# A change to a kernel

A Trainium2 kernel in raw Bass. Each change is traced through the code before it is run; then its result is given, and at the end why.

## The inputs

From the reference program:

~~~python
D_MODEL = 1024
BATCH = 1
SEQ = 1024
DEPTH = 1
DEC_BATCH = 8
DEC_SEQ = 16
PAST_LEN = 128
CHUNK = 64
MIX_WIDTH = D_MODEL
RMS_EPS = 1e-6
R_HEAD_DIM = 64
R_WIDTH = MIX_WIDTH // 2
R_HEADS = R_WIDTH // R_HEAD_DIM
R_DECAY_LORA = 64
R_AAA_LORA = 64
R_GATE_LORA = 160
P_RWKV = 3 * R_WIDTH + R_DECAY_LORA + R_AAA_LORA + R_GATE_LORA
R_SPLITS = (R_WIDTH, 2 * R_WIDTH, 3 * R_WIDTH, 3 * R_WIDTH + R_DECAY_LORA,
            3 * R_WIDTH + R_DECAY_LORA + R_AAA_LORA)
LN_X_EPS = 64e-5
L2_EPS = 1e-12
A_HEAD_DIM = 64
A_WIDTH = MIX_WIDTH - R_WIDTH
A_HEADS = A_WIDTH // A_HEAD_DIM
A_KV_HEADS = 2
A_GROUP = A_HEADS // A_KV_HEADS
A_KV_WIDTH = A_KV_HEADS * A_HEAD_DIM
A_SCALE = A_HEAD_DIM ** -0.5
WINDOW = 128
W_CHUNKS = WINDOW // CHUNK
BAND = (W_CHUNKS + 1) * CHUNK
P_TOTAL = P_RWKV + A_WIDTH + 2 * A_KV_WIDTH
PEER_HEADS = 8
PEER_QDIM = 256
PEER_HALF = PEER_QDIM // 2
N_KEYS = 128
N_EXPERTS = N_KEYS * N_KEYS
PEER_TOPK = 16
PEER_BLOCK = 256
~~~

The reference program's inputs, by name, type and shape:

~~~text
x_prompt: float32 [1, 1024, 1024]
x_sample: float32 [8, 16, 1024]
state_rwkv_shift: float32 [1, 8, 1, 1824]
state_rwkv_wkv: float32 [1, 8, 8, 64, 64]
cache_swa_k: float32 [1, 8, 128, 2, 64]
cache_swa_v: float32 [1, 8, 128, 2, 64]
norm_mix_g: float32 [1, 1024]
w_in: float32 [1, 1024, 2592]
rwkv_mu: float32 [1, 1824]
rwkv_w0: float32 [1, 512]
rwkv_w2: float32 [1, 64, 512]
rwkv_a0: float32 [1, 512]
rwkv_a2: float32 [1, 64, 512]
rwkv_g2: float32 [1, 160, 512]
rwkv_k_k: float32 [1, 512]
rwkv_k_a: float32 [1, 512]
rwkv_r_k: float32 [1, 8, 64]
rwkv_ln_w: float32 [1, 512]
rwkv_ln_b: float32 [1, 512]
attn_sinks: float32 [1, 8]
attn_out_g: float32 [1, 512]
w_out: float32 [1, 1024, 1024]
norm_ffn_g: float32 [1, 1024]
peer_w_q: float32 [1, 1024, 2048]
peer_key1: float32 [1, 128, 128]
peer_key2: float32 [1, 128, 128]
peer_down: float32 [1, 16384, 1024]
peer_up: float32 [1, 16384, 1024]
norm_final_g: float32 [1024]
~~~

## The kernel

This version passes the check below. Parts that the changes do not touch are left out, as marked.

~~~python
import math
from contextlib import ExitStack
import numpy as np
import concourse.bass as bass
from concourse import mybir
F32 = mybir.dt.float32
U32 = mybir.dt.uint32
ALU = mybir.AluOpType
ACT = mybir.ActivationFunctionType
AX = mybir.AxisListType
P = 128
D = 1024
SEQ = 1024
SAMPLES, STEPS = 8, 16
TOKENS = SEQ + SAMPLES * STEPS
TILES = TOKENS // P
PROMPT_TILES = SEQ // P
HEADS, HD = 8, 64
RW = HEADS * HD
LORA = 64
GLORA = 160
# ... lines 22 to 25 left out
PAIRS = HEADS // 2
# ... lines 27 to 33 left out
TOPK = 16
SLOTS = 8 * TOPK
TRI_I, TRI_X, TRI_S, IND, MASK2, MASKN, RC_COLS = 0, 128, 256, 384, 392, 648, 776
RKC, LNW, LNB, OUTG, SINK = 0, RW, 2 * RW, 3 * RW, 4 * RW
# ... lines 38 to 45 stand in the diff
    def __init__(self, ctx, nc, name, per=1, first=None):
        self.sem, self.per, self.first = ctx.enter_context(nc.semaphore(name)), per, first or per
    def due(self, t, k):
        return k if isinstance(t, int) and t == 0 else t * self.per + (self.first - self.per + k)
    def of(self, t):
# ... lines 51 to 64 left out
def row(vec):
    return vec.rearrange("(a n) -> a n", a=1)
def project(nc, A, C):
    with ExitStack() as ctx:
        def sb(name, shape, dt=F32):
            return ctx.enter_context(nc.sbuf_tensor("pj_" + name, shape, dt))
# ... lines 71 to 74 left out
        ident = sb("ident_a", [P, P])
# ... lines 76 to 103 left out
            sp.dma_start(ident[:, :], A["ident"]).then_inc(const_loaded.sem, 16)
# ... lines 105 to 192 left out
        def _(pe):
# ... lines 194 to 229 left out
            products(TILES - 2, 1, TILES // 2 - 1)
# ... lines 231 to 253 stand in the diff
    for last, slots, on_vector in STAGES:
        for m in range(first, last + 1):
            upto.append(round(done + slots * (m - first + 1) / (last - first + 1)))
            share[m] = on_vector
        first, done = last + 1, done + slots
# ... lines 259 to 266 left out
SLOTS_UPTO, ON_VECTOR = stage_tables()
HALF = SLOTS // 2
ON_PE = [s for s in range(SLOTS) if s not in ON_VECTOR]
class Experts:
    def __init__(self, *work, first, last):
        self.work, self.first, self.last, self.mark, self.done = work, first, last, BEGIN - 1, [0] * len(work)
    def upto(self, mark, table=SLOTS_UPTO):
        while self.mark < mark:
            self.mark += 1
            if self.mark == BEGIN:
                self.first()
            for n, (run, lag) in enumerate(self.work):
                end = table[max(0, min(self.mark - lag, len(table) - 1))]
                if end > self.done[n]:
                    run(range(self.done[n], end))
                    self.done[n] = end
# ... lines 283 to 292 left out
        self.ahead, self.experts, self.mark = ahead, experts, 0
    def upto(self, mark):
        while self.mark < mark:
            self.mark += 1
            if self.ahead and self.mark < BEGIN:
                self.ahead.upto(MARKS + self.mark)
            if self.ahead and self.mark == BEGIN:
                self.ahead.finish()
            self.experts.upto(self.mark)
class Alone:
    def upto(self, mark):
        pass
def constants(nc, ctx):
    sb = lambda name, shape: ctx.enter_context(nc.sbuf_tensor("cn_" + name, shape, F32))
    return {
        "ident": sb("ident", [P, P]),
        "ident2": sb("ident2", [P, HD]),
        "rc": sb("rc", [P, RC_COLS]),
        "bc": sb("bc", [P, BC_COLS]),
        "w2a2": sb("w2a2", [P, 2 * RW]),
# ... lines 313 to 321 stand in the diff
             (C["w2a2"][0:LORA, 0:RW], A["w2"]), (C["w2a2"][LORA:P, RW:], A["a2"]),
             (C["g2a"][:, :], A["g2"][0:P, :]), (C["g2b"][0:GLORA - P, :], A["g2"][P:GLORA, :]),
# ... lines 324 to 357 stand in the diff
        bk = sb("bk", [P, 2, RW])
        arT = sb("arT", [P, PAIRS, 2 * P])
        bkT = sb("bkT", [P, 2, PAIRS, P])
# ... lines 361 to 367 stand in the diff
        expert = sb("expert", [P, SLOTS], U32)
        stat = sb("stat", [P, 4])
        def part(buf, at, shape):
            names = "abcd"[:len(buf.shape) - 1]
            flat = buf[tuple([slice(None)] * len(buf.shape))]
            if len(buf.shape) > 2:
                flat = flat.rearrange(f"p {' '.join(names)} -> p ({' '.join(names)})")
            n = math.prod(shape)
            flat = flat[:, at:at + n]
            if len(shape) == 2:
                flat = flat.rearrange("p (a b) -> p a b", b=shape[1])
            if len(shape) == 3:
                flat = flat.rearrange("p (a b c) -> p a b c", b=shape[1], c=shape[2])
            return flat
# ... lines 382 to 384 left out
        X = part(p_cur, 0, (HEADS, P))
        rpT = part(p_cur, HEADS * P, (PAIRS, P))
# ... lines 387 to 393 stand in the diff
        aT = part(arT, 0, (KC, P))
        wring = [part(buf, at, (D,)) for buf, at in ((ex, 0), (ex, D), (fac, 0), (fac, D), (p_cur, 0), (xs, 0))]
# ... lines 396 to 403 left out
        ps = ctx.enter_context(nc.psum_tensor("mx_ps", [P, 8, 512], F32))
        bank = lambda n: ps[:, n, :]
# ... lines 406 to 408 left out
        GB = (0, 1, 4, 5)
# ... lines 410 to 413 left out
        tile_end = flag("mix_tile_end", 3, 4)
# ... lines 415 to 421 left out
        xs_ready = flag("xs_ready")
# ... lines 423 to 432 stand in the diff
        kk_norm = flag("kk_norm")
        factors = flag("factors", 5)
# ... lines 435 to 452 left out
        gh_out = flag("gh_out", 4, SAMPLES)
        g_ready = flag("g_ready", 4, SAMPLES)
# ... lines 455 to 461 stand in the diff
        gn_std = flag("gn_std")
        y_done = flag("y_done")
# ... lines 464 to 494 left out
        sexp = flag("sexp")
# ... lines 496 to 502 stand in the diff
        coefs = flag("coefs", SLOTS)
        diags = flag("diags", len(ON_PE))
        pe_used = flag("pe_used", len(ON_PE))
        dve_used = flag("dve_used", len(ON_VECTOR))
        ssq2_ready = flag("ssq2_ready")
# ... lines 508 to 513 stand in the diff
            sample = m["sample"]
# ... lines 515 to 518 left out
            for dst, name in ((mu, "mu"), (kac, "k_a")):
                sp.dma_start(dst, row(A[name]).to_broadcast([P, A[name].shape[0]])).then_inc(vec_in.sem, 16)
            if sample:
                sp.wait_ge(prev_in.sem, prev_in.due(t, 16))
                sp.dma_start(xs[0:P:STEPS, :], A["state_shift"]).then_inc(prev_fix.sem, 16)
                for b in range(SAMPLES):
                    sp.dma_start(m["kv"][:, b, 0:P], A["cache_k"][b]).then_inc(kv_in2.sem, 16)
# ... lines 526 to 535 stand in the diff
                             .rearrange("(n p) c -> p n c", p=P)).then_inc(kv_in.sem, 16)
                sp.dma_start(m["amask"][:, :], A["mask_prompt"][bass.ds(src, P), :]).then_inc(mask_in.sem, 16)
        def mix_scalar(act, t, m, slots):
            sample, nk, width = m["sample"], m["nk"], m["width"]
            blocks = lambda ap, n: ap.rearrange("p (a n) -> p a n", n=n)
            if not sample:
                act.wait_ge(tile_end.sem, tile_end.due(t, 0))
# ... lines 543 to 554 left out
            act.wait_ge(kk_ss.sem, kk_ss.due(t, 1))
# ... lines 556 to 563 stand in the diff
            act.activation(ex[:, 2, :], bank(5), ACT.Exp, scale=-1.0).then_inc(exps_ready.sem, 1)
            act.activation(ex[:, 0, :], bank(5), ACT.Exp).then_inc(exps_ready.sem, 1)
            act.activation(ex[:, 3, :], bank(0), ACT.Exp).then_inc(exps_ready.sem, 1)
            act.activation(pc[:, :, :], blocks(ps[:, 1, 0:32], 8), ACT.Exp).then_inc(exps_ready.sem, 1)
            slots.upto(7)
            for n, dst in enumerate((arT[:, :, 0:P], arT[:, :, P:2 * P], bT, kT)):
                act.wait_ge(facT_out.sem, facT_out.due(t, n + 1))
                act.activation(dst, blocks(bank(2 + n), P), ACT.Copy).then_inc(facT_ready.sem, 1)
# ... lines 572 to 577 left out
            for i in range(m["applied"] - 1):
# ... lines 579 to 582 left out
                ins = act.activation(pwT[:, i % 2, :, :], blocks(banks(2, 2), P), ACT.Copy)
                if i < m["applied"] - 2:
                    ins = act.activation(pw[:, (i + 1) % 2, :, :], blocks(banks(4, 2), P), ACT.Copy)
                ins.then_inc(sq_ready.sem, 1)
            slots.upto(17)
            act.wait_ge(y0_out.sem, y0_out.due(t, 1))
            act.activation(y[:, :], bank(3), ACT.Copy).then_inc(y0_ready.sem, 1)
            for n in range(m["maps"]):
                slots.upto(18 + n)
# ... lines 592 to 602 stand in the diff
            slots.upto(28)
            act.wait_ge(qkT_out.sem, qkT_out.due(t, 1))
            act.activation(qT[:, :, :], blocks(bank(1), P), ACT.Copy)
            act.activation(m["keyT"], banks(m["kt_bank"], 3)[:, 0:nk * P], ACT.Copy).then_inc(qkT_ready.sem, 1)
            for h in range(HEADS):
# ... lines 608 to 610 left out
                act.activation(m["sc"][d], m["sc"][d], ACT.Exp, bias=ast[:, 2, h:h + 1],
                               scale=SCALE, accum_out=ast[:, 3, h:h + 1]).then_inc(pr_ready.sem, 1)
# ... lines 613 to 621 left out
        def mix_vector(dve, t, m, slots):
            link = Link(dve, dve_link, t)
            sample, nk, width = m["sample"], m["nk"], m["width"]
            B = lambda c, n: bc[:, c:c + n]
            h3 = lambda ap: ap.rearrange("p (h c) -> p h c", c=HD)
            blocks = lambda ap, n: ap.rearrange("p (a n) -> p a n", n=n)
            per_head = lambda ap: ap.unsqueeze(2).to_broadcast([P, HEADS, HD])
            r, k, vv = (xs[:, n * RW:(n + 1) * RW] for n in range(3))
# ... lines 630 to 636 left out
            link(dve.tensor_tensor(xs[:, :], xs[:, :], mu, ALU.mult))
# ... lines 638 to 668 stand in the diff
                if sample:
                    link(dve.tensor_tensor(bk[:, n, :], f[:, :], ex[:, 3, :], ALU.mult))
                    dve.tensor_scalar(m["bk_odd"][:, n, :], bk[:, n, :], m["rowm"][:, 1:2], None, ALU.mult)
                    ins = dve.tensor_scalar(bk[:, n, :], bk[:, n, :], m["rowm"][:, 0:1], None, ALU.mult)
                else:
                    ins = dve.tensor_tensor(bk[:, n, :], f[:, :], ex[:, 3, :], ALU.mult)
            ins.then_inc(factors.sem, 1)
# ... lines 676 to 691 left out
            for i in range(m["applied"]):
# ... lines 693 to 696 left out
                dve.tensor_tensor(X, X, blocks(banks(0, 2), P), ALU.add).then_inc(x_ready.sem, 1)
            slots.upto(17)
            dve.wait_ge(rp_out.sem, rp_out.due(t, 1))
            ins = dve.tensor_tensor(rpT, blocks(bank(2), P), arT[:, :, P:2 * P], ALU.add)
            if sample:
                link(ins)
                cm = lambda e: m["colm"][:, e, :].unsqueeze(1).to_broadcast([P, PAIRS, P])
# ... lines 704 to 725 stand in the diff
            for n in range(m["maps"]):
                slots.upto(22 + n)
                next_state(n)
                if n + 4 < m["maps"]:
                    state_map(n + 4)
            dve.wait_ge(y0_ready.sem, y0_ready.due(t, 1))
            link(dve.tensor_tensor(y[:, :], y[:, :], bank(m["y_bank"]), ALU.add))
# ... lines 733 to 752 stand in the diff
                slots.upto(29 + h)
# ... lines 754 to 756 left out
                link(dve.tensor_tensor(m["sc"][d], bank(m["sc_bank"][d])[:, 0:width],
                                       m["amask"][:, :], ALU.add))
                link(dve.tensor_reduce(ast[:, 0, h:h + 1], m["sc"][d], AX.X, ALU.max))
# ... lines 760 to 764 left out
            dve.tensor_tensor(ast[:, 4, :], B(SINK, HEADS), ast[:, 1, :], ALU.subtract).then_inc(sink_in.sem, 1)
            dve.wait_ge(sink_exp.sem, sink_exp.due(t, 1))
            link(dve.tensor_tensor(ast[:, 5, :], ast[:, 3, :], ast[:, 4, :], ALU.add))
# ... lines 768 to 775 stand in the diff
            dve.wait_ge(o_std.sem, o_std.due(t, 1))
            link(dve.reciprocal(ast[:, 7, :], ast[:, 6, :]))
            link(dve.tensor_tensor(h3(y[:, :]), h3(y[:, :]), per_head(ast[:, 7, :]), ALU.mult))
            dve.tensor_tensor(cat[:, RW:D], y[:, :], B(OUTG, RW), ALU.mult).then_inc(cat_ready.sem, 1)
            link.close()
        def mix_tensor(pe, t, m, slots):
            sample, nk, width = m["sample"], m["nk"], m["width"]
            half = lambda o: slice(o * HD, (o + 1) * HD)
            if not sample:
                pe.wait_ge(tile_end.sem, tile_end.due(t, 0))
            pe.matmul(bank(4), ones(KK_ROW), g2b[KK_ROW:KK_ROW + 1, :], start=True, stop=True,
                      tile_position=(KK_ROW, 0)).then_inc(kkc_out.sem, 1)
# ... lines 788 to 791 left out
            pe.transpose(ps[0:GLORA - P, 0, 2 * P:3 * P], lora[:, 2 * P:], ident[:, :]).then_inc(loraT_out.sem, 1)
            slots.upto(3)
            pe.wait_ge(loraT_ready.sem, loraT_ready.due(t, 1))
            for n, at in enumerate((W0_ROW, A0_ROW)):
                pe.matmul(bank(1 + n), loraT[:, 0:P], w2a2[:, n * RW:(n + 1) * RW], start=True, stop=False)
# ... lines 797 to 806 stand in the diff
            pe.matmul(bank(0), rc[:, TRI_S:TRI_S + P], sa[:, 0, :], start=True, stop=True)
            for q in range(PAIRS):
                last = pe.matmul(ps[:, 1, 8 * q:8 * q + 8], sa[:, 0, q * P:(q + 1) * P], rc[:, IND:IND + 8],
# ... lines 810 to 816 stand in the diff
                for q in range(PAIRS):
# ... lines 818 to 881 left out
            def transition(n):
                b = n % 4
                factor = m["bk_odd"] if n >= 4 else bk
                rows = slice(32 * b, 32 * b + 32)
                for h in range(HEADS):
# ... lines 887 to 895 left out
                    last = pe.matmul(ps[half(o), GB[b], 256 + q * HD:256 + (q + 1) * HD], kappa, value,
                                     start=False, stop=True, tile_position=tp)
# ... lines 898 to 906 stand in the diff
                transition(n)
            pe.wait_ge(rp_ready.sem, rp_ready.due(t, 1))
            pe.wait_ge(y0_ready.sem, y0_ready.due(t, 1))
            y_bank = m["y_bank"]
            for n in range(m["maps"]):
                slots.upto(22 + n)
                b, odd = n % 4, n >= 4
                rows = slice(32 * b, 32 * b + 32)
                pe.wait_ge(g_ready.sem, g_ready.due(t, n + 1))
                pe.wait_ge(h_ready.sem, h_ready.due(t, n + 1))
                if sample:
                    if n == 0:
                        pe.wait_ge(s_loaded.sem, 32 * SAMPLES)
                    if n >= 2:
                        pe.wait_ge(s_ready.sem, s_ready.due(t, n - 1))
# ... lines 922 to 930 stand in the diff
            slots.upto(28)
            pe.wait_ge(kv_in.sem, kv_in.due(t, 16))
# ... lines 933 to 938 stand in the diff
                last = pe.transpose(ps[:, m["kt_bank"] + n // 4, (n % 4) * P:(n % 4 + 1) * P],
# ... lines 940 to 1157 left out
        with ExitStack() as own:
            def sb1(name, shape):
# ... lines 1160 to 1166 stand in the diff
                "column": lambda n: 2 * (n % 4) + n // 4,
                "kv": sb1("kv", [P, NK, 256]), "amask": sb1("amask", [P, 3 * P]), "keyT": keyT_s[:, :],
                "sc": [sc_s[:, n, :] for n in range(2)], "prT": [prT_s[:, n, :] for n in range(2)],
                "bk_odd": sb1("bk_odd", [P, 2, RW]), "rpT_odd": sb1("rpT_odd", [P, PAIRS, P]),
                "rowm": sb1("rowm", [P, 2]), "colm": sb1("colm", [P, 2, P]), "S": lambda b: states[:, b, :, :],
                "kt_bank": 3, "sc_bank": [5, 2], "prT_bank": [3, 4], "o_bank": 1, "y_bank": 6,
            }
            block = own.enter_context(nc.Block())
            @block.sync
            def _(sp):
                sp.dma_start(m["rowm"][:, :], A["rowm"]).then_inc(consts.sem, 16)
# ... lines 1178 to 1187 left out
                for dst, src in copies:
                    sp.dma_start(dst, src).then_inc(copied.sem, 16)
# ... lines 1190 to 1196 stand in the diff
                sp.wait_ge(copied.sem, 16 * len(copies))
# ... lines 1198 to 1201 left out
            @block.vector
# ... lines 1203 to 1209 stand in the diff
            @block.tensor
# ... lines 1211 to 1214 left out
        with ExitStack() as own:
            def sb2(name, shape, dt=F32):
                return own.enter_context(nc.sbuf_tensor("ex_" + name, shape, dt))
            two = lambda buf, at: [part(buf, at + n * 2 * P, (2 * P,)) for n in range(2)]
# ... lines 1219 to 1237 stand in the diff
            def experts_gpsimd(pool, t):
                pool.wait_ge(handed.sem, handed.due(t, 1)).then_inc(row_free.sem, 1)
# ... lines 1240 to 1253 stand in the diff
                        act.wait_ge(dotted.sem, dotted.due(t, s + 1))
# ... lines 1255 to 1259 left out
                    for s in slots:
                        if s in ON_PE:
                            n = ON_PE.index(s)
                            act.wait_ge(coefs.sem, coefs.due(t, s + 1))
                            act.wait_ge(pe_used.sem, pe_used.due(t, n + 1))
                            act.activation(diag[:, n % DIAGS, :], ident[:, :], ACT.Copy, scale=coef[:, s:s + 1])\
                               .then_inc(diags.sem, 1)
                def last():
                    act.wait_ge(ssq2_ready.sem, ssq2_ready.due(t, 1))
                    act.activation(stat[:, 3:4], stat[:, 3:4], ACT.Sqrt).then_inc(std2_ready.sem, 1)
                return Experts((coefficients, 0), first=lambda: None, last=last)
            def experts_tensor(pe, t):
# ... lines 1272 to 1279 stand in the diff
                                                 start=n == 0, stop=n == len(ON_PE) - 1)
                            last.then_inc(pe_used.sem, 1)
                return Experts((add, ADD_LAG), first=lambda: None, last=lambda: None)
            def hand_over(dve, t):
# ... lines 1284 to 1291 stand in the diff
                    dve.tensor_copy(x2c[:, :], x2[:, :]).then_inc(end_link.sem, 1)
# ... lines 1293 to 1307 stand in the diff
                                                     in1=x2c[:, :], op0=ALU.mult, op1=ALU.add)\
                               .then_inc(dve_used.sem, 1)
                def last():
                    link = Link(dve, end_link, t)
                    link.n = 1
                    dve.wait_ge(dve_used.sem, dve_used.due(t, len(ON_VECTOR) + VECTOR_CREDIT))
                    dve.wait_ge(pe_used.sem, pe_used.due(t, len(ON_PE) + DIAGS))
# ... lines 1315 to 1318 left out
                       .then_inc(ssq2_ready.sem, 1)
# ... lines 1320 to 1326 stand in the diff
                return Experts((dots, 0), (add, ADD_LAG), first=first, last=last)
            block = own.enter_context(nc.Block())
            T = PROMPT_TILES
            @block.sync
            def _(sp):
                sp.sem_inc(y_stored.sem, 16)
                sp.dma_start(rc[:, :], A["rc"][0]).then_inc(late_consts.sem, 16)
                sp.wait_ge(late_consts.sem, 16)
                sp.sem_inc(tile_end.sem, 1)
# ... lines 1336 to 1347 stand in the diff
            @block.gpsimd
# ... lines 1349 to 1352 left out
            def _(act):
                act.sem_inc(tile_end.sem, 1)
                ahead = None
                for t in range(T):
                    experts = experts_scalar(act, t)
# ... lines 1358 to 1403 left out
        C = constants(nc, ctx)
# ... lines 1405 to 1409 left out
    rc = np.zeros((2, P, RC_COLS), np.float32)
# ... lines 1411 to 1468 left out
    A = {name: nc.dram_tensor(name, x.shape, F32, kind="ExternalInput").ap() for name, x in arrays.items()}
# ... lines 1470 to 1479 left out
~~~

## The check

Each version is built for the chip and then run in the instruction-level simulator with its race detector on. The run must end, and the outputs must be finite and agree with the reference within bounds. A version can fail by a data race, a semaphore race, a deadlock, NaN or inf, wrong values, a read of memory that it has not written, or a refusal by the build. The simulator fills memory that was never written with NaN and refuses most reads of bytes that still belong to an earlier tile.

## Change 1, to the kernel above

~~~diff
--- before.py
+++ after.py
@@ -38,8 +38,8 @@
 BC_COLS = 4 * RW + HEADS
 NEG = -1e30
 W0_ROW, A0_ROW, KK_ROW = 32, 64, 96
-DVE_LINKS = 55
-DVE_LINKS_SAMPLE = 58
+DVE_LINKS = 56
+DVE_LINKS_SAMPLE = 63
 ROUTE_LINKS = 43
 END_LINKS = 5
 class Signal:
@@ -231,23 +231,23 @@
             products(TILES - 1, 0, TILES // 2)
 CAND = [(0, 1, 16), (1, 1, 8), (2, 1, 5), (3, 1, 4), (4, 1, 3), (5, 3, 2), (8, 8, 1)]
 NCAND = sum(n * m for _, n, m in CAND)
-RING = 8
+RING = 11
 DIAGS = 8
 VECTOR_CREDIT = 8
 WRING = 6
 MARKS = 71
 BEGIN, END = 6, MARKS + 4
-STAGES = ((7, 3, 0.3),
-          (16, 21, 0.5),
-          (25, 18, 0.4),
-          (28, 7, 0.1),
-          (38, 22, 0.3),
-          (42, 7, 0.7),
-          (48, 11, 0.8),
-          (59, 16, 0.0),
-          (67, 12, 0.0),
-          (71, 2, 0.3),
-          (END, 9, 0.3))
+STAGES = ((6, 2, 0.5), (7, 4, 0.5),
+          (16, 19, 0.4),
+          (25, 16, 0.4),
+          (28, 7, 0.2),
+          (38, 21, 0.3),
+          (42, 5, 0.7),
+          (48, 9, 0.8),
+          (59, 17, 0.0),
+          (67, 13, 0.0),
+          (71, 4, 0.3),
+          (MARKS + 1, 1, 0.5), (MARKS + 2, 0, 0.5), (MARKS + 3, 5, 0.5), (END, 5, 0.5))
 ADD_LAG = 1
 def stage_tables():
     upto, share, first, done = [0] * BEGIN, {}, BEGIN, 0
@@ -313,9 +313,8 @@
         "g2a": sb("g2a", [P, RW]),
         "g2b": sb("g2b", [P, RW]),
         "keysT": sb("keysT", [P, 2, P]),
-        "gain_final": sb("gain_final", [P, D]),
         "iota": sb("iota", [P, NCAND]),
-        "G": sb("G", [P, 4, PAIRS, P]), "H": sb("H", [P, 4, PAIRS, P]),
+        "G": sb("G", [P, 4, PAIRS, HD]), "H": sb("H", [P, 4, PAIRS, HD]),
     }
 def constant_loads(A, C):
     loads = [(C["ident"][:, :], A["ident"]), (C["ident2"][:, :], A["ident2"]), (C["rc"][:, :], A["rc"][1]),
@@ -324,34 +323,27 @@
              (C["g2b"][W0_ROW:W0_ROW + 1, :], row(A["w0"])), (C["g2b"][A0_ROW:A0_ROW + 1, :], row(A["a0"])),
              (C["g2b"][KK_ROW:KK_ROW + 1, :], row(A["k_k"])),
              (C["keysT"][:, 0, :], A["key1T"]), (C["keysT"][:, 1, :], A["key2T"]),
-             (C["gain_final"][:, :], row(A["norm_final"]).to_broadcast([P, D])),
              (C["iota"][:, :], row(A["iota"]).to_broadcast([P, NCAND]))]
     for name, at, n in (("r_k", RKC, RW), ("ln_w", LNW, RW), ("ln_b", LNB, RW), ("out_g", OUTG, RW),
                         ("sinks", SINK, HEADS)):
         loads.append((C["bc"][:, at:at + n], row(A[name]).to_broadcast([P, n])))
     return loads
 def constant_zeros(C):
-    return (C["w2a2"][0:LORA, RW:], C["w2a2"][LORA:P, 0:RW], C["G"][:, :, :, :], C["H"][:, :, :, :])
+    return (C["w2a2"][0:LORA, RW:], C["w2a2"][LORA:P, 0:RW])
 def mix_and_route(nc, A, C):
     with ExitStack() as ctx:
         def sb(name, shape, dt=F32):
             return ctx.enter_context(nc.sbuf_tensor("mx_" + name, shape, dt))
         def flag(name, per=1, first=None):
             return Signal(ctx, nc, name, per, first)
-        ident, ident2, rc, bc, w2a2, g2a, g2b, keysT, gain_f, iota, G, H = (C[n] for n in (
-            "ident", "ident2", "rc", "bc", "w2a2", "g2a", "g2b", "keysT", "gain_final", "iota", "G", "H"))
+        ident, ident2, rc, bc, w2a2, g2a, g2b, keysT, iota, G, H = (C[n] for n in (
+            "ident", "ident2", "rc", "bc", "w2a2", "g2a", "g2b", "keysT", "iota", "G", "H"))
         p_cur = sb("p_cur", [P, P_TOTAL])
         xs = sb("xs", [P, P_RWKV])
-        lora = sb("lora", [P, 2 * LORA + GLORA])
         loraT = sb("loraT", [P, 3 * P])
         sa = sb("sa", [P, 2, RW])
-        gate_r = sb("gate_r", [P, RW])
         ex = sb("ex", [P, 4, RW])
         pc = sb("pc", [P, PAIRS, 8])
-        kk = sb("kk", [P, RW])
-        k2 = sb("k2", [P, RW])
-        work = sb("work", [P, RW])
-        work2 = sb("work2", [P, RW])
         small = sb("small", [P, 8, HEADS])
         bonus = sb("bonus", [P, HEADS])
         fac = sb("fac", [P, 4, RW])
@@ -361,7 +353,7 @@
         pqb = sb("pqb", [P, 2, PAIRS, 2 * P])
         pqk = sb("pqk", [P, 2, PAIRS, 2 * P])
         y = sb("y", [P, RW])
-        S = sb("S", [P, PAIRS, P])
+        S = sb("S", [P, PAIRS, HD])
         ast = sb("ast", [P, 8, HEADS])
         best = sb("best", [P, 8, TOPK])
         gate = sb("gate", [P, 8, TOPK])
@@ -387,7 +379,9 @@
         mu = part(ex, 0, (P_RWKV,))
         kac = part(arT, 0, (RW,))
         cat = part(sa, 0, (D,))
-        qT = part(kk, 0, (PAIRS, P))
+        kk, k2, work2, work = (part(pqb, n * RW, (RW,)) for n in range(4))
+        qT = part(pqb, 2 * RW, (PAIRS, P))
+        lora = part(fac, 0, (2 * LORA + GLORA,))
         big = part(pqb, 0, (16, P))
         gain = part(pqb, 0, (D,))
         s12 = part(pqk, 0, (16, P))
@@ -423,10 +417,10 @@
         lora_in = flag("lora_in")
         loraT_out = flag("loraT_out")
         loraT_ready = flag("loraT_ready")
-        lora_out = flag("lora_out", 2)
+        lora_out = flag("lora_out")
         kkc_out = flag("kkc_out")
         sig_ready = flag("sig_ready")
-        gate_ready = flag("gate_ready")
+        gate_out = flag("gate_out")
         cum_done = flag("cum_done")
         exps_ready = flag("exps_ready", 5)
         kk_ss = flag("kk_ss")
@@ -455,7 +449,6 @@
         h_ready = flag("h_ready", 4, SAMPLES)
         st_out = flag("st_out", 4, SAMPLES)
         s_ready = flag("s_ready", 4, SAMPLES)
-        s_zeroed = flag("s_zeroed")
         s_loaded = flag("s_loaded")
         s_stored = flag("s_stored")
         gn_var = flag("gn_var")
@@ -496,7 +489,7 @@
         route_link = flag("route_dve_link", ROUTE_LINKS)
         passed = flag("dve_passed")
         handed = flag("handed", 2)
-        row_in = [flag(f"row_in{r}", 16 * len(range(r, SLOTS, RING))) for r in range(RING)]
+        row_in = [flag(f"row_in{r}", 16) for r in range(RING)]
         row_free = flag("row_free")
         dotted = flag("dotted", SLOTS)
         gelued = flag("gelued", SLOTS)
@@ -508,6 +501,7 @@
         std2_ready = flag("std2_ready")
         y_ready = flag("y_ready")
         y_stored = flag("y_stored", 16)
+        gain_f_in = flag("gain_f_in", 16)
         end_link = flag("end_dve_link", END_LINKS)
         proj = A["proj"]
         def mix_sync(sp, t, m, src):
@@ -526,10 +520,9 @@
                     sp.dma_start(m["kv"][:, b, P:2 * P], A["cache_v"][b]).then_inc(kv_in2.sem, 16)
                 sp.dma_start(m["kv"][:, SAMPLES, :], proj[bass.ds(P + src, P), K0:P_TOTAL]).then_inc(kv_in.sem, 16)
                 sp.dma_start(m["amask"][:, :], A["mask_sample"]).then_inc(mask_in.sem, 16)
-                sp.wait_ge(s_zeroed.sem, 1)
                 for b in range(SAMPLES):
                     for o in range(2):
-                        sp.dma_start(m["S"](b)[o * HD:(o + 1) * HD, :, o * HD:(o + 1) * HD],
+                        sp.dma_start(m["S"](b)[o * HD:(o + 1) * HD, :, :],
                                      A["state_wkvT"][b, o]).then_inc(s_loaded.sem, 16)
             else:
                 sp.dma_start(m["kv"][:, :, :], proj[bass.ds(src, 2 * P), K0:P_TOTAL]
@@ -556,8 +549,6 @@
             act.activation(small[:, 1, :], small[:, 0, :], ACT.Sqrt).then_inc(kk_norm.sem, 1)
             act.wait_ge(lora_out.sem, lora_out.due(t, 1))
             act.activation(sa[:, :, :], ps[:, 1:3, :], ACT.Sigmoid).then_inc(sig_ready.sem, 1)
-            act.wait_ge(lora_out.sem, lora_out.due(t, 2))
-            act.activation(gate_r[:, :], bank(3), ACT.Copy).then_inc(gate_ready.sem, 1)
             slots.upto(5)
             act.wait_ge(cum_done.sem, cum_done.due(t, 1))
             act.activation(ex[:, 1, :], bank(4), ACT.Exp).then_inc(exps_ready.sem, 1)
@@ -592,11 +583,9 @@
                 if n >= 4:
                     act.wait_ge(st_out.sem, st_out.due(t, n - 3))
                     act.wait_ge(s_ready.sem, s_ready.due(t, n - 3))
-                act.wait_ge(g_ready.sem, g_ready.due(t, n + 1))
-                for o in range(2):
-                    q = slice(o * HD, (o + 1) * HD)
-                    ins = act.activation(H[q, n % 4, :, q], blocks(ps[q, GB[n % 4], 256:512], HD), ACT.Copy)
-                ins.then_inc(h_ready.sem, 1)
+                act.wait_ge(gh_out.sem, gh_out.due(t, n + 1))
+                act.activation(H[:, n % 4, :, :], blocks(ps[:, GB[n % 4], 256:512], HD), ACT.Copy)\
+                   .then_inc(h_ready.sem, 1)
             slots.upto(26)
             act.wait_ge(gn_var.sem, gn_var.due(t, 1))
             act.activation(small[:, 5, :], small[:, 4, :], ACT.Sqrt).then_inc(gn_std.sem, 1)
@@ -638,31 +627,31 @@
             dve.tensor_tensor(xs[:, :], xs[:, :], p_cur[:, 0:P_RWKV], ALU.add).then_inc(xs_ready.sem, 1)
             dve.wait_ge(xs_ready.sem, xs_ready.due(t, 1))
             dve.wait_ge(kkc_out.sem, kkc_out.due(t, 1))
-            link(dve.tensor_tensor(kk[:, :], k, bank(4), ALU.mult))
-            link(dve.tensor_tensor(work[:, :], kk[:, :], kk[:, :], ALU.mult))
-            dve.tensor_reduce(small[:, 0, :], h3(work[:, :]), AX.X, ALU.add).then_inc(kk_ss.sem, 1)
+            link(dve.tensor_tensor(kk, k, bank(4), ALU.mult))
+            link(dve.tensor_tensor(work, kk, kk, ALU.mult))
+            dve.tensor_reduce(small[:, 0, :], h3(work), AX.X, ALU.add).then_inc(kk_ss.sem, 1)
             slots.upto(3)
             dve.wait_ge(kk_norm.sem, kk_norm.due(t, 1))
             link(dve.tensor_scalar(small[:, 1, :], small[:, 1, :], L2_EPS, None, ALU.max))
             link(dve.reciprocal(small[:, 1, :], small[:, 1, :]))
-            link(dve.tensor_tensor(h3(kk[:, :]), h3(kk[:, :]), per_head(small[:, 1, :]), ALU.mult))
+            link(dve.tensor_tensor(h3(kk), h3(kk), per_head(small[:, 1, :]), ALU.mult))
             slots.upto(4)
             dve.wait_ge(sig_ready.sem, sig_ready.due(t, 1))
             a = sa[:, 1, :]
-            link(dve.scalar_tensor_tensor(out=work[:, :], in0=a, scalar=-1.0, in1=kac, op0=ALU.add, op1=ALU.mult))
-            link(dve.scalar_tensor_tensor(out=k2[:, :], in0=work[:, :], scalar=1.0, in1=k, op0=ALU.add, op1=ALU.mult))
-            link(dve.tensor_tensor(work2[:, :], kk[:, :], a, ALU.mult))
-            link(dve.tensor_tensor(work[:, :], r, k2[:, :], ALU.mult))
-            link(dve.tensor_tensor(work[:, :], work[:, :], B(RKC, RW), ALU.mult))
-            dve.tensor_reduce(bonus[:, :], h3(work[:, :]), AX.X, ALU.add)
+            link(dve.scalar_tensor_tensor(out=work, in0=a, scalar=-1.0, in1=kac, op0=ALU.add, op1=ALU.mult))
+            link(dve.scalar_tensor_tensor(out=k2, in0=work, scalar=1.0, in1=k, op0=ALU.add, op1=ALU.mult))
+            link(dve.tensor_tensor(work2, kk, a, ALU.mult))
+            link(dve.tensor_tensor(work, r, k2, ALU.mult))
+            link(dve.tensor_tensor(work, work, B(RKC, RW), ALU.mult))
+            dve.tensor_reduce(bonus[:, :], h3(work), AX.X, ALU.add)
             slots.upto(5)
             dve.wait_ge(exps_ready.sem, exps_ready.due(t, 1))
-            dve.scalar_tensor_tensor(out=fac[:, 0, :], in0=kk[:, :], scalar=-1.0, in1=ex[:, 1, :],
+            dve.scalar_tensor_tensor(out=fac[:, 0, :], in0=kk, scalar=-1.0, in1=ex[:, 1, :],
                                      op0=ALU.mult, op1=ALU.mult).then_inc(factors.sem, 1)
             dve.wait_ge(exps_ready.sem, exps_ready.due(t, 3))
             dve.tensor_tensor(fac[:, 1, :], r, ex[:, 0, :], ALU.mult).then_inc(factors.sem, 1)
-            dve.tensor_tensor(fac[:, 2, :], work2[:, :], ex[:, 2, :], ALU.mult).then_inc(factors.sem, 1)
-            dve.tensor_tensor(fac[:, 3, :], k2[:, :], ex[:, 2, :], ALU.mult).then_inc(factors.sem, 1)
+            dve.tensor_tensor(fac[:, 2, :], work2, ex[:, 2, :], ALU.mult).then_inc(factors.sem, 1)
+            dve.tensor_tensor(fac[:, 3, :], k2, ex[:, 2, :], ALU.mult).then_inc(factors.sem, 1)
             slots.upto(6)
             dve.wait_ge(exps_ready.sem, exps_ready.due(t, 4))
             for n, f in enumerate((work2, k2)):
@@ -704,22 +693,28 @@
                 dve.tensor_tensor(m["rpT_odd"][:, :, :], rpT, cm(1), ALU.mult)
                 ins = dve.tensor_tensor(rpT, rpT, cm(0), ALU.mult)
             ins.then_inc(rp_ready.sem, 1)
+            def decays(n):
+                dve.wait_ge(exps_ready.sem, exps_ready.due(t, 5))
+                first = m["column"](n)
+                step = m["column"](n + 1) - first
+                of = pc[:, :, first:first + 3 * step + 1:step].rearrange("p q n -> p n q").unsqueeze(3)
+                link(dve.tensor_tensor(G[:, :, :, :], of.to_broadcast([P, 4, PAIRS, HD]),
+                                       ident2[:, :].unsqueeze(1).unsqueeze(1).to_broadcast([P, 4, PAIRS, HD]), ALU.mult))
             def state_map(n):
+                if n >= 4:
+                    b = m["column"](n)
+                    link(dve.tensor_tensor(G[:, n % 4, :, :], pc[:, :, b:b + 1].to_broadcast([P, PAIRS, HD]),
+                                           ident2[:, :].unsqueeze(1).to_broadcast([P, PAIRS, HD]), ALU.mult))
                 dve.wait_ge(gh_out.sem, gh_out.due(t, n + 1))
-                b = m["column"](n)
-                for o in range(2):
-                    s = slice(o * HD, (o + 1) * HD)
-                    for q in range(PAIRS):
-                        ins = dve.scalar_tensor_tensor(out=G[s, n % 4, q, s], in0=ident2[s, :],
-                                                       scalar=pc[s, q, b:b + 1],
-                                                       in1=ps[s, GB[n % 4], q * HD:(q + 1) * HD],
-                                                       op0=ALU.mult, op1=ALU.add)
-                ins.then_inc(g_ready.sem, 1)
+                dve.tensor_tensor(G[:, n % 4, :, :], G[:, n % 4, :, :], blocks(ps[:, GB[n % 4], 0:256], HD), ALU.add)\
+                   .then_inc(g_ready.sem, 1)
             def next_state(n):
                 dve.wait_ge(st_out.sem, st_out.due(t, n + 1))
                 dve.wait_ge(h_ready.sem, h_ready.due(t, n + 1))
-                dve.tensor_tensor(m["S"](m["column"](n)), blocks(bank(2 + n % 2), P), H[:, n % 4, :, :], ALU.add)\
+                dve.tensor_tensor(m["S"](m["column"](n)), blocks(ps[:, 2 + n % 2, 0:256], HD), H[:, n % 4, :, :],
+                                  ALU.add)\
                    .then_inc(s_ready.sem, 1)
+            decays(0)
             for n in range(4):
                 slots.upto(18 + n)
                 state_map(n)
@@ -733,20 +728,20 @@
             link(dve.tensor_reduce(small[:, 2, :], h3(y[:, :]), AX.X, ALU.add))
             link(dve.tensor_scalar(small[:, 2, :], small[:, 2, :], 1.0 / HD, None, ALU.mult))
             link(dve.tensor_tensor(h3(y[:, :]), h3(y[:, :]), per_head(small[:, 2, :]), ALU.subtract))
-            link(dve.tensor_tensor(work[:, :], y[:, :], y[:, :], ALU.mult))
-            link(dve.tensor_reduce(small[:, 3, :], h3(work[:, :]), AX.X, ALU.add))
+            link(dve.tensor_tensor(work, y[:, :], y[:, :], ALU.mult))
+            link(dve.tensor_reduce(small[:, 3, :], h3(work), AX.X, ALU.add))
             dve.tensor_scalar(small[:, 4, :], small[:, 3, :], 1.0 / HD, LN_EPS, ALU.mult, ALU.add)\
                .then_inc(gn_var.sem, 1)
-            link(dve.tensor_tensor(h3(work[:, :]), per_head(bonus[:, :]), h3(vv), ALU.mult))
+            link(dve.tensor_tensor(h3(work), per_head(bonus[:, :]), h3(vv), ALU.mult))
             slots.upto(27)
             dve.wait_ge(gn_std.sem, gn_std.due(t, 1))
             link(dve.reciprocal(small[:, 5, :], small[:, 5, :]))
             link(dve.tensor_tensor(h3(y[:, :]), h3(y[:, :]), per_head(small[:, 5, :]), ALU.mult))
             link(dve.tensor_tensor(y[:, :], y[:, :], B(LNW, RW), ALU.mult))
             link(dve.tensor_tensor(y[:, :], y[:, :], B(LNB, RW), ALU.add))
-            link(dve.tensor_tensor(y[:, :], y[:, :], work[:, :], ALU.add))
-            dve.wait_ge(gate_ready.sem, gate_ready.due(t, 1))
-            dve.tensor_tensor(cat[:, 0:RW], y[:, :], gate_r[:, :], ALU.mult).then_inc(y_done.sem, 1)
+            link(dve.tensor_tensor(y[:, :], y[:, :], work, ALU.add))
+            dve.wait_ge(gate_out.sem, gate_out.due(t, 1))
+            dve.tensor_tensor(cat[:, 0:RW], y[:, :], bank(2), ALU.mult).then_inc(y_done.sem, 1)
             dve.wait_ge(mask_in.sem, mask_in.due(t, 16))
             for h in range(HEADS):
                 d = h % 2
@@ -768,8 +763,8 @@
             link(dve.reciprocal(ast[:, 5, :], ast[:, 5, :]))
             dve.wait_ge(o_out.sem, o_out.due(t, 8))
             link(dve.tensor_tensor(h3(y[:, :]), h3(bank(m["o_bank"])), per_head(ast[:, 5, :]), ALU.mult))
-            link(dve.tensor_tensor(work[:, :], y[:, :], y[:, :], ALU.mult))
-            link(dve.tensor_reduce(ast[:, 6, :], h3(work[:, :]), AX.X, ALU.add))
+            link(dve.tensor_tensor(work, y[:, :], y[:, :], ALU.mult))
+            link(dve.tensor_reduce(ast[:, 6, :], h3(work), AX.X, ALU.add))
             dve.tensor_scalar(ast[:, 6, :], ast[:, 6, :], 1.0 / HD, RMS_EPS, ALU.mult, ALU.add)\
                .then_inc(o_var.sem, 1)
             slots.upto(38)
@@ -797,10 +792,6 @@
                 last = pe.matmul(bank(1 + n), ones(at), g2b[at:at + 1, :], start=False, stop=True,
                                  tile_position=(at, 0))
             last.then_inc(lora_out.sem, 1)
-            pe.matmul(bank(3), loraT[:, P:2 * P], g2a[:, :], start=True, stop=False)
-            pe.matmul(bank(3), loraT[0:GLORA - P, 2 * P:3 * P], g2b[0:GLORA - P, :], start=False, stop=True)\
-              .then_inc(lora_out.sem, 1)
-            slots.upto(5)
             pe.wait_ge(sig_ready.sem, sig_ready.due(t, 1))
             pe.matmul(bank(4), rc[:, TRI_X:TRI_X + P], sa[:, 0, :], start=True, stop=True)
             pe.matmul(bank(5), rc[:, TRI_I:TRI_I + P], sa[:, 0, :], start=True, stop=True)
@@ -810,7 +801,6 @@
                                  start=True, stop=True)
             last.then_inc(cum_done.sem, 1)
             slots.upto(7)
-            pe.wait_ge(gate_ready.sem, gate_ready.due(t, 1))
             pe.wait_ge(exps_ready.sem, exps_ready.due(t, 5))
             pe.wait_ge(factors.sem, factors.due(t, 5))
             for n in range(4):
@@ -898,9 +888,10 @@
                 last.then_inc(gh_out.sem, 1)
             def state_product(n):
                 for q in range(PAIRS):
-                    last = pe.matmul(ps[:, 2 + n % 2, q * P:(q + 1) * P], G[:, n % 4, q, :],
-                                     m["S"](m["column"](n))[:, q, :],
-                                     start=True, stop=True)
+                    for o in range(2):
+                        last = pe.matmul(ps[half(o), 2 + n % 2, q * HD:(q + 1) * HD], G[half(o), n % 4, q, :],
+                                         m["S"](m["column"](n))[half(o), q, :],
+                                         start=True, stop=True, tile_position=(o * HD, o * HD))
                 last.then_inc(st_out.sem, 1)
             for n in range(4):
                 slots.upto(18 + n)
@@ -922,9 +913,11 @@
                 elif n:
                     pe.wait_ge(s_ready.sem, s_ready.due(t, n))
                 for q in range(PAIRS):
-                    pe.matmul(ps[rows, y_bank, q * P:(q + 1) * P], (m["rpT_odd"] if odd else rpT)[:, q, rows],
-                              m["S"](m["column"](n))[:, q, :], start=not sample or (q == 0 and not odd), stop=not sample or odd,
-                              skip_group_check=sample)
+                    for o in range(2):
+                        h = 2 * q + o
+                        pe.matmul(ps[rows, y_bank, h * HD:(h + 1) * HD], (m["rpT_odd"] if odd else rpT)[half(o), q, rows],
+                                  m["S"](m["column"](n))[half(o), q, :], start=not sample or (h == 0 and not odd),
+                                  stop=not sample or odd, skip_group_check=sample, tile_position=(o * HD, 32 * b))
                 state_product(n)
                 if n + 4 < m["maps"]:
                     transition(n + 4)
@@ -933,6 +926,9 @@
             if sample:
                 pe.wait_ge(kv_in2.sem, 16 * 2 * SAMPLES)
             pe.wait_ge(s_ready.sem, s_ready.due(t, m["maps"]))
+            pe.matmul(bank(2), loraT[:, P:2 * P], g2a[:, :], start=True, stop=False)
+            pe.matmul(bank(2), loraT[0:GLORA - P, 2 * P:3 * P], g2b[0:GLORA - P, :], start=False, stop=True)\
+              .then_inc(gate_out.sem, 1)
             for j in range(4):
                 pe.transpose(ps[:, 1, j * P:(j + 1) * P], p_cur[:, Q0 + j * P:Q0 + (j + 1) * P], ident[:, :])
             for n in range(nk):
@@ -1160,7 +1156,7 @@
                 return own.enter_context(nc.sbuf_tensor("st_" + name, shape, F32))
             NK = SAMPLES + 1
             keyT_s = sb1("keyT", [P, NK * P])
-            states = sb1("states", [P, SAMPLES, PAIRS, P])
+            states = sb1("states", [P, SAMPLES, PAIRS, HD])
             sc_s, prT_s = (sb1(n, [P, 2, 3 * P]) for n in ("scores", "probsT"))
             m = {
                 "sample": True, "nk": NK, "width": 3 * P, "maps": SAMPLES, "applied": 4,
@@ -1190,7 +1186,7 @@
                 sp.wait_ge(s_ready.sem, SAMPLES)
                 for b in range(SAMPLES):
                     for o in range(2):
-                        sp.dma_start(A["wkvT_sample"][b, o], m["S"](b)[o * HD:(o + 1) * HD, :, o * HD:(o + 1) * HD])\
+                        sp.dma_start(A["wkvT_sample"][b, o], m["S"](b)[o * HD:(o + 1) * HD, :, :])\
                           .then_inc(s_stored.sem, 16)
                 route_sync(sp, 0, SEQ)
                 sp.wait_ge(s_stored.sem, 32 * SAMPLES)
@@ -1203,7 +1199,6 @@
             def _(dve):
                 dve.memset(loraT[32:64, 2 * P:], 1.0)
                 dve.memset(loraT[64:P, 2 * P:], 1.0).then_inc(ones_ready.sem, 1)
-                dve.memset(states[:, :, :, :], 0.0).then_inc(s_zeroed.sem, 1)
                 dve.wait_ge(consts.sem, 32)
                 mix_vector(dve, 0, m, none)
                 route_vector(dve, 0, none)
@@ -1219,19 +1214,22 @@
             m = {
                 "sample": False, "nk": 2, "width": 2 * P, "maps": 4, "applied": 5,
                 "column": lambda n: n, "S": lambda b: S[:, :, :],
-                "kv": sb2("kv", [P, 2, 256]), "amask": sb2("amask", [P, 2 * P]), "keyT": part(work2, 0, (2 * P,)),
-                "sc": two(k2, 0), "prT": two(sb2("probsT", [P, 4 * P]), 0),
+                "kv": sb2("kv", [P, 2, 256]), "amask": sb2("amask", [P, 2 * P]), "keyT": part(pqk, 8 * P, (2 * P,)),
+                "sc": two(pqk, 4 * P), "prT": two(pqk, 0),
                 "kt_bank": 4, "sc_bank": [5, 2], "prT_bank": [3, 4], "o_bank": 1, "y_bank": 0,
             }
             x2c = sb2("x2c", [P, D])
             tnc = sb2("tnc", [P, D])
-            y_out = part(pqk, 0, (D,))
+            y_out, gain_f = part(pqk, 0, (D,)), part(pqk, D, (D,))
             expert_c = sb2("expert_c", [P, SLOTS], U32)
             gate_c = sb2("gate_c", [P, SLOTS])
             coef = sb2("coef", [P, SLOTS])
             diag = sb2("diag", [P, DIAGS, P])
             rows = sb2("rows", [P, RING, 2 * D])
             down, up = rows[:, :, 0:D], rows[:, :, D:2 * D]
+            def load_gain(sp, t):
+                sp.wait_ge(tile_end.sem, tile_end.due(t, 0))
+                sp.dma_start(gain_f, row(A["norm_final"]).to_broadcast([P, D])).then_inc(gain_f_in.sem, 16)
             def store_y(sp, t):
                 sp.wait_ge(y_ready.sem, y_ready.due(t, 1))
                 sp.dma_start(A["y"][bass.ds(t * P, P), :], y_out).then_inc(y_stored.sem, 16)
@@ -1240,14 +1238,14 @@
                 for s in range(SLOTS):
                     if s == HALF:
                         pool.wait_ge(handed.sem, handed.due(t, 2)).then_inc(row_free.sem, 1)
-                    old = s - RING if s >= RING else max(range(s, SLOTS, RING))
-                    used, on, credit = (dve_used, ON_VECTOR, VECTOR_CREDIT) if old in ON_VECTOR else (pe_used, ON_PE, DIAGS)
-                    count = on.index(old) + 1 + credit - (len(on) if s < RING else 0)
-                    assert count > 0
-                    pool.wait_ge(used.sem, used.due(t, count)).then_inc(row_free.sem, 1)
-                    pool.indirect_dma_start(rows[:, s % RING, :], None, A["experts"],
+                    g = t * SLOTS + s
+                    if g >= RING:
+                        u, old = divmod(g - RING, SLOTS)
+                        used, on, credit = (dve_used, ON_VECTOR, VECTOR_CREDIT) if old in ON_VECTOR else (pe_used, ON_PE, DIAGS)
+                        pool.wait_ge(used.sem, used.due(u, on.index(old) + 1 + credit)).then_inc(row_free.sem, 1)
+                    pool.indirect_dma_start(rows[:, g % RING, :], None, A["experts"],
                                             bass.IndirectOffsetOnAxis(expert_c[:, s:s + 1], 0))\
-                        .then_inc(row_in[s % RING].sem, 16)
+                        .then_inc(row_in[g % RING].sem, 16)
             def experts_scalar(act, t):
                 def coefficients(slots):
                     for s in slots:
@@ -1272,8 +1270,9 @@
                 def add(slots):
                     for s in slots:
                         if s in ON_PE:
-                            n, r = ON_PE.index(s), s % RING
-                            pe.wait_ge(row_in[r].sem, row_in[r].due(t, 16 * (s // RING + 1)))
+                            n, g = ON_PE.index(s), t * SLOTS + s
+                            r = g % RING
+                            pe.wait_ge(row_in[r].sem, 16 * (g // RING + 1))
                             pe.wait_ge(diags.sem, diags.due(t, n + 1))
                             for c in range(2):
                                 last = pe.matmul(bank(6 + c), diag[:, n % DIAGS, :], up[:, r, c * 512:(c + 1) * 512],
@@ -1284,8 +1283,8 @@
                 dve.tensor_copy(expert_c[:, 0:HALF], expert[:, 0:HALF]).then_inc(handed.sem, 1)
             def experts_vector(dve, t):
                 def first():
-                    for n in row_in:
-                        dve.wait_ge(n.sem, n.due(t, 0))
+                    for r in range(RING if t else 0):
+                        dve.wait_ge(row_in[r].sem, 16 * len(range(r, t * SLOTS, RING)))
                     dve.tensor_copy(expert_c[:, HALF:], expert[:, HALF:]).then_inc(handed.sem, 1)
                     dve.tensor_copy(tnc[:, :], tn[:, :])
                     dve.tensor_copy(gate_c[:, :], gate[:, :, :].rearrange("p h k -> p (h k)"))
@@ -1293,15 +1292,16 @@
                     dve.wait_ge(end_link.sem, end_link.due(t, 1))
                 def dots(slots):
                     for s in slots:
-                        r = s % RING
-                        dve.wait_ge(row_in[r].sem, row_in[r].due(t, 16 * (s // RING + 1)))
+                        g = t * SLOTS + s
+                        r = g % RING
+                        dve.wait_ge(row_in[r].sem, 16 * (g // RING + 1))
                         dve.tensor_tensor_reduce(out=down[:, r, :], in0=down[:, r, :], in1=tnc[:, :],
                                                  scale=1.0, scalar=0.0, op0=ALU.mult, op1=ALU.add,
                                                  accum_out=coef[:, s:s + 1]).then_inc(dotted.sem, 1)
                 def add(slots):
                     for s in slots:
                         if s in ON_VECTOR:
-                            n, r = ON_VECTOR.index(s), s % RING
+                            n, r = ON_VECTOR.index(s), (t * SLOTS + s) % RING
                             dve.wait_ge(coefs.sem, coefs.due(t, s + 1))
                             dve.wait_ge(dve_used.sem, dve_used.due(t, n + VECTOR_CREDIT))
                             dve.scalar_tensor_tensor(out=x2c[:, :], in0=up[:, r, :], scalar=coef[:, s:s + 1],
@@ -1320,7 +1320,8 @@
                     dve.wait_ge(std2_ready.sem, std2_ready.due(t, 1))
                     link(dve.reciprocal(stat[:, 3:4], stat[:, 3:4]))
                     dve.wait_ge(y_stored.sem, y_stored.due(t, 16))
-                    link(dve.scalar_tensor_tensor(out=y_out, in0=x2c[:, :], scalar=stat[:, 3:4], in1=gain_f[:, :],
+                    dve.wait_ge(gain_f_in.sem, 16 * (min(t, T - 1) + 1))
+                    link(dve.scalar_tensor_tensor(out=y_out, in0=x2c[:, :], scalar=stat[:, 3:4], in1=gain_f,
                                                   op0=ALU.mult, op1=ALU.mult))
                     dve.sem_inc(y_ready.sem, 1)
                     link.close()
@@ -1336,12 +1337,14 @@
                 for t in range(T):
                     mix_sync(sp, t + 1, m, t * P)
                     if t:
+                        load_gain(sp, t + 1)
                         store_y(sp, t - 1)
                     route_sync(sp, t + 1, t * P)
+                load_gain(sp, T + 1)
                 store_y(sp, T - 1)
                 store_y(sp, T)
                 for o in range(2):
-                    sp.dma_start(A["wkvT_prompt"][o], S[o * HD:(o + 1) * HD, :, o * HD:(o + 1) * HD])\
+                    sp.dma_start(A["wkvT_prompt"][o], S[o * HD:(o + 1) * HD, :, :])\
                       .then_inc(s_stored.sem, 16)
                 sp.wait_ge(y_stored.sem, 16 * (T + 2))
                 sp.wait_ge(s_stored.sem, 32 * (SAMPLES + 1))
~~~

### Trace

1. Hunks in order.
- Constants: DVE_LINKS 55 to 56, DVE_LINKS_SAMPLE 58 to 63; RING 8 to 11; new STAGES.
- `constants`: `gain_final` gone; `G`, `H` shrink to HD columns per pair, without zeroing.
- `lora` moves into `fac`; `kk`, `k2`, `work2`, `work`, `qT` into `pqb`; `gate_r` is gone; `S` is halved.
- Flags: `gate_ready`, `s_zeroed` out; `gate_out`, `gain_f_in` in; three more `row_in`.
- ACT: the gate copy goes; the `H` copy waits for `gh_out` instead of `g_ready`.
- DVE: `decays`, a new `state_map`, `next_state` on 256 columns, and `cat` reads `bank(2)`.
- PE: the gate matmul moves after the maps, into bank 2; `slots.upto(5)` goes; state and y products split by `o`.
- Sample block: compact `states`, no memset.
- Experts block: `sc`, `prT`, `keyT`, `gain_f` in `pqk`; rows indexed by `g = t * SLOTS + s`; `load_gain`.

2. Space. `rows` grows 3 * 2048 * 4 = 24576 bytes per partition. Removed: `gain_final` 4096, `G` and `H` 4096 each, `lora` 1152, `gate_r` 2048, four RW buffers 8192, `S` 1024, in all 24704. The net is 128 bytes less, so space closes. `states` gives back another 8192 in the sample block.

3. Link counts. `decays(0)` adds one link: 55 + 1 = 56. The sample tile has maps 4 to 7, one more link each: 58 + 1 + 4 = 63. Both agree.

4. STAGES sum: 2+4+19+16+7+21+5+9+17+13+4+1+0+5+5 = 128. Can dots outrun the ring? At mark m the DVE dots to table[m] with its adds issued to table[m-2]. The worst gap is table[75] - table[73] = 128 - 118 = 10, within 11. At marks 7 and 8 it is 6. With the share at 0.5, about five of those ten need diags, within DIAGS = 8.

5. PE without `upto(5)`. At `upto(3)` PE adds table[73] = 118 slots; DVE slot 127 needs slot 116 used, which holds. `upto(7)` follows `cum_done`; ACT reaches its own `upto(7)` after the exps, and DVE `last()` at mark 6 waits only for PE's previous-tile adds. PE's mark-7 adds need slots 0 and 1, whose coefficients belong to mark 6. No cycle appears.

6. Ring semaphores. Row g waits for `16 * (g // RING + 1)`: g = 0 gives 16, g = 11 gives 32 on r = 0, g = 128 gives 192 on r = 7. `first()` at t = 1, r = 7: len(range(7,128,11)) = 11, so 176, the count before g = 128. The next load of a row is issued only after the use of the old one, so increments do not mix.

7. `gain_f` at `pqk[1024:2048]`. `load_gain(t + 1)` follows `tile_end.due(t+1, 0)`, and expert e waits for 16 * (e + 1). Loop trips 1 to T-1 give T-1 loads and the trailing one the T-th; experts T-1 and T both want 16 * T. `keyT` at 1024 is written at mark 28, after the gain is read at mark 6. `y_out` 0..1023 is likewise finished before `prT` and `sc`. Closed.

8. `pqb` aliases: kk 0..511, k2 512..1023, work2 1024..1535, work 1536..2047. The last reads of `work2` and `k2` feed `bk`, before `factors` reaches 5; PE's factor transposes wait for that count. `qT` takes dead `work2`. The intra-chunk writers of `pqb` and the wait before `gain` is loaded are left out. `lora` in `fac` is read by the transposes behind `loraT_out`, before `fac[:, 0, :]` is written behind `exps_ready`.

9. `G` and `H` without zeros: each 64-row half is fully written and PE reads only `half(o)`. `decays`: prompt columns 0,1,2,3; sample columns 0,2,4,6 by `first:first+7:2`. Map n + 4 rewrites `G[n % 4]` after `st_out` n + 1. Values close.

10. The `H` copy. Before, ACT waited for `g_ready`, so the DVE's reads of `GB[n % 4]` had ended. Now ACT has `act.wait_ge(gh_out.sem, gh_out.due(t, n + 1))` and reads `ps[:, GB[n % 4], 256:512]`, while the DVE behind the same `gh_out` reads `ps[:, GB[n % 4], 0:256]`. Is there another order for n = 0? ACT's earlier step is the `y0_ready` copy, DVE's is `decays(0)`; neither waits for the other's read. The Trainium skill's page on PSUM says that a ScalarE read and a VectorE read of one bank and quadrant collide even on disjoint columns. Bank 0 (n = 0), all four quadrants, is therefore touched by both engines with no order. The same holds for banks 1, 4 and 5. This suspicion stays open as a fault.

11. Gate in bank 2. PE writes it after `s_ready.due(t, m["maps"])`, so `next_state` has left banks 2 and 3. The reader is `dve.tensor_tensor(cat[:, 0:RW], y[:, :], bank(2), ALU.mult)`. The next writer is the score of h = 1, `sc_bank` [5, 2]. On prompt tiles ACT's `upto(28)` needs mark-28 dots, which DVE issues only at `upto(29)`, after `cat`; `qkT_ready` then follows the read. On the sample tile `none` gives no dots: ACT passes `gn_std`, before `cat`, and can raise `qkT_ready`. PE's score waits are left out, so whether `y_done` guards bank 2 there cannot be told.

12. The y products. `tile_position=(o * HD, 32 * b)` puts row tiles 0 and 64 into the same `ps[rows, y_bank]`. The same skill page says that different row tiles writing one bank and quadrant must be kept apart in time. No wait stands between o = 0 and o = 1. Accumulation itself is right: on the sample tile only h = 0 of an even map clears the bits of its quadrant, and the odd map adds.

13. The state product puts o = 0 and o = 1 into different quadrants of bank 2 + n % 2, rows 0-63 and 64-127, so bits and values stand. The state DMAs into compact `S` cover every byte read.

14. Weighing. Counts, space, ring order and values hold. The first exposed place is the ACT and DVE pair on bank `GB[0]` in the sample tile, where the removed `g_ready` wait was the only order; the row-tile writes and the sample tile's bank 2 come after it. The forecast is a PSUM bank conflict, with the reservation that two reads may be judged harmless.

Verdict before the run: it fails with a data race (chance of passing: 46 in 100).

### Result

The version failed with a data race.

~~~text
PsumBankConflict: PSUM bank conflict (core 0): Activation READ(mx_ps) and the earlier DVE READ(mx_ps) both use PSUM bank 0, partitions 0-31, and nothing orders them: the earlier instruction is DVE instruction #105 and engine Activation is only synchronized with DVE instructions through #100.
Prior Instruction I-1079 : DVE TensorTensor wait:S[gh_out]>=1 out=[dt.float32@cn_G_set:[[1024, 128], [1, 256]]] in=[dt.float32@cn_G_set:[[1024, 128], [1, 256]], dt.float32@mx_ps_set:[[4096, 128], [1, 256]]] op=AluOpType.add  update:S[g_ready]++1
Current Instruction I-907 : ACT Activation wait:S[gh_out]>=1 out=[dt.float32@cn_H_set:[[1024, 128], [1, 256]]] in=[dt.float32@mx_ps_set+256:[[4096, 128], [1, 256]], 0, 1, 0] func=ActivationFunctionType.Copy  update:S[h_ready]++1
  F
~~~

## Trying a fix

Step 10 found it: Activation I-907 is the `H` copy, DVE I-1079 (#105) the `G` addition, both behind `gh_out` 1 on bank 0; Activation is ordered only through #100. The `H` copy needs `g_ready` again. Step 11's bank 2 likely lacks an order, too: `y_done` supplies it.

~~~diff
--- before.py
+++ after.py
@@ -584,5 +584,5 @@
                     act.wait_ge(st_out.sem, st_out.due(t, n - 3))
                     act.wait_ge(s_ready.sem, s_ready.due(t, n - 3))
-                act.wait_ge(gh_out.sem, gh_out.due(t, n + 1))
+                act.wait_ge(g_ready.sem, g_ready.due(t, n + 1))
                 act.activation(H[:, n % 4, :, :], blocks(ps[:, GB[n % 4], 256:512], HD), ACT.Copy)\
                    .then_inc(h_ready.sem, 1)
@@ -930,4 +930,5 @@
             pe.matmul(bank(2), loraT[0:GLORA - P, 2 * P:3 * P], g2b[0:GLORA - P, :], start=False, stop=True)\
               .then_inc(gate_out.sem, 1)
+            pe.wait_ge(y_done.sem, y_done.due(t, 1))
             for j in range(4):
                 pe.transpose(ps[:, 1, j * P:(j + 1) * P], p_cur[:, Q0 + j * P:Q0 + (j + 1) * P], ident[:, :])
~~~

`g_ready` n + 1 follows the DVE's read of `GB[n % 4]` and implies `gh_out`, so all eight maps are ordered; no DVE step before it needs that `H` copy. The `y_done` wait follows `gate_out` on PE, and `cat` needs nothing PE issues later, so no cycle appears. Link counts and space stay. The remaining risk is the row tiles of the y products in one bank, and the left-out users of `pqb` and `pqk`. Chance of passing: 62 in 100.

The patched version failed with a data race.

~~~text
PsumBankConflict: PSUM bank conflict (core 0): PE WRITE(mx_ps) and the earlier PE WRITE(mx_ps) both use PSUM bank 6, partitions 0-31, and nothing orders them: the earlier instruction is PE instruction #760 and engine PE is only synchronized with PE instructions through #687. PSUM collision: two Tensor Engine matmuls from different row tiles (stationary operands at SBUF partitions 0 and 64, tiling mode 64x32) write the same PSUM bank quadrant (partitions 0-31 and 0-31) without ordering. The PE array runs different row tiles of one tiling mode concurrently; on trn2 this is NRT error 1004 (PSUM_COLLISION) at 4 or more fp32 columns per matmul and silently wrong sums at 1-2 columns. Order the two with a semaphore wait, or put them on different banks. (neuron-cc's scheduler fences such pairs, in a pass concourse does not run; Tile serializes the accesses to each PSUM bank.)
[cut]
~~~

### A second try, on top of the first

The first fault is gone: the bank 0 message is replaced by one that it hid, foreseen in step 12. Two PE writes share bank 6, partitions 0-31, from row tiles 0 and 64 in mode 64x32; the earlier is PE instruction #760, with PE ordered only through #687. In the sample tile `y_bank` is 6, and `tile_position=(o * HD, 32 * b)` gives these places for o = 0 and 1 with b = 0. The change's split by `o` set it off; queue order does not part row tiles. A repair needs a completed o = 0 group before o = 1: one signal per map. A wait on `st_out` instead, with `state_product` moved ahead of o = 1, would let `next_state` overwrite `S` before o = 1 reads it. `state_product` writes other quadrants per `o` and needs nothing.

~~~diff
--- before.py
+++ after.py
@@ -450,4 +450,5 @@
         st_out = flag("st_out", 4, SAMPLES)
         s_ready = flag("s_ready", 4, SAMPLES)
+        y_half = flag("y_half", 4, SAMPLES)
         s_loaded = flag("s_loaded")
         s_stored = flag("s_stored")
@@ -913,10 +914,14 @@
                 elif n:
                     pe.wait_ge(s_ready.sem, s_ready.due(t, n))
-                for q in range(PAIRS):
-                    for o in range(2):
+                for o in range(2):
+                    if o:
+                        pe.wait_ge(y_half.sem, y_half.due(t, n + 1))
+                    for q in range(PAIRS):
                         h = 2 * q + o
-                        pe.matmul(ps[rows, y_bank, h * HD:(h + 1) * HD], (m["rpT_odd"] if odd else rpT)[half(o), q, rows],
-                                  m["S"](m["column"](n))[half(o), q, :], start=not sample or (h == 0 and not odd),
-                                  stop=not sample or odd, skip_group_check=sample, tile_position=(o * HD, 32 * b))
+                        last = pe.matmul(ps[rows, y_bank, h * HD:(h + 1) * HD], (m["rpT_odd"] if odd else rpT)[half(o), q, rows],
+                                         m["S"](m["column"](n))[half(o), q, :], start=not sample or (h == 0 and not odd),
+                                         stop=not sample or odd, skip_group_check=sample, tile_position=(o * HD, 32 * b))
+                    if not o:
+                        last.then_inc(y_half.sem, 1)
                 state_product(n)
                 if n + 4 < m["maps"]:
~~~

Each o = 1 group now waits for the finished o = 0 group; map n + 4 reaches the same quadrant only behind `gh_out` and `g_ready`, after map n. h = 0 still comes first, so the bits are cleared once. `y_half` rises by 8 on the sample tile and 4 on a prompt tile, as `due` counts, and PE waits only on its own earlier work. One semaphore is added; faults in the prompt block may still be hidden. Chance of passing: 69 in 100.

The patched version passed the check.

The pass bears out the row tiles as the second fault; the passing patched version was not run on a chip. `g_ready` and `y_half` cure real conflicts. The second try's "A repair needs a completed o = 0 group" is too strict: the message also offers different banks. Among what is given up are the overlaps of ACT's `H` copy with the DVE's add and of the two row tiles. The `y_done` wait rests on left-out score waits, no run tested it alone, and step 11 already finds prompt tiles ordered.

## Why change 1 failed

The Trainium skill's PSUM page gives both rules: two engines may not use one bank and quadrant at once, even for two reads, nor may two TensorE row tiles write there together. Before the change, `g_ready` ordered the reads, and each y product took all partitions of a padded `S`, with no `tile_position`. A chip would be harmed too when either pair overlaps: `PSUM_COLLISION` for both, and mostly wrong data for the two reads.

The trace in hindsight. The forecast was right. Step 10 decided it, with the first message's cause, bank and map. Step 2 is false in its sum: it leaves out `probsT`, whose 4 * 128 * 4 = 2048 bytes also leave the experts block, so the net there is 2176 bytes less and not 128; that space closes still holds. Step 5 is false in "waits only for PE's previous-tile adds": `last()` also waits for `dve_used`, `std2_ready`, `y_stored` and `gain_f_in`. Step 12's "even map" holds only in the code's own sense: `odd = n >= 4`, so maps 0 to 3, whose sample columns are 0, 2, 4 and 6, all clear, and maps 4 to 7 add. Step 12's second fault, two row tiles in one bank, was real: the run of the first try showed it, and step 14 had placed it behind the ACT and DVE pair. Steps 8 and 11 rested on left-out lines. The first message settles step 14's reservation about two reads. The pass speaks for the `pqb` aliases, which the patched version keeps. It does not tell whether the sample tile's `bank(2)` needed `y_done`.

To carry over. When a wait on a second engine's flag is replaced by a wait on the common producer, check whether that flag also kept the two engines' PSUM accesses, reads and writes alike, apart by bank and quadrant, whatever columns they touch. When a matmul is split by row tiles, check that their writes to one bank and quadrant are kept apart too.
